# A change to a kernel

A Trainium2 kernel in raw Bass. Each change is traced through the code before it is run; then its result is given, and at the end why.

## The inputs

From the reference program:

~~~python
D_MODEL = 1024
BATCH = 1
SEQ = 1024
DEPTH = 1
GRID_W = 64
CTX_LEN = 256
D_MIX = D_MODEL
D_ATTN = D_MIX // 2
D_POOL = D_MIX - D_ATTN
MLA_HEADS = 4
QK_NOPE_DIM = 128
QK_ROPE_DIM = 64
QK_HEAD_DIM = QK_NOPE_DIM + QK_ROPE_DIM
V_HEAD_DIM = D_ATTN // MLA_HEADS
Q_LORA_RANK = 256
KV_LORA_RANK = 128
ROPE_AXIS_DIM = QK_ROPE_DIM // 2
ROPE_BASE = 10000.0
POOL_WINDOWS = (2, 4, 8, 16)
POOL_GROUPS = len(POOL_WINDOWS)
POOL_GROUP_DIM = D_POOL // POOL_GROUPS
Q_BLOCK = 128
NORM_EPS = 1e-6
OFF_CQ = 0
OFF_CKV = OFF_CQ + Q_LORA_RANK
OFF_KR = OFF_CKV + KV_LORA_RANK
OFF_GA = OFF_KR + QK_ROPE_DIM
OFF_PIN = OFF_GA + D_ATTN
OFF_GP = OFF_PIN + D_POOL
D_IN_PROJ = OFF_GP + D_POOL
DEPTH_2 = 2
N_EVEN = (DEPTH_2 + 1) // 2
N_ODD = DEPTH_2 // 2
CHUNK = 64
EPS = 1e-6
RET_HEADS = 4
RET_DV = D_MODEL // 2 // RET_HEADS
RET_DK = RET_DV
GLA_HEADS = 4
GLA_DV = D_MODEL // 2 // GLA_HEADS
GLA_DK = GLA_DV // 2
GLA_RANK = 16
GLA_TAU = 16.0
AB_IN = sum(AB_SIZES)
HGRN_DK = 128
def setup_inputs(seed=0):
    out = dict(first_inputs(seed))
    for name, value in second_inputs(seed + 1).items():
        if name != "x":
            out[name + "_2"] = value
    return out
def setup_inputs(seed=0):
    import zlib
    import numpy as np
    out = dict(_drawn_inputs(seed))
    spreads = {}
    factors = {'ctx': 6.634,
     'c_ctx': 3.5,
     'b_mod': 3.04,
     'q_lora_g': 8.0,
     'kv_lora_g': 6.098,
     'q_norm_g': 8.0,
     'k_norm_g': 8.0,
     'pool_scale': 2.733,
     'norm_mix_g_2': 2.807,
     'norm_ffn_g_2': 7.829,
     'final_norm_g_2': 8.098,
     'gla_b_a2_2': 3.723,
     'ret_norm_g_2': 21.721,
     'gla_norm_g_2': 8.0,
     'hgrn_lb_logits_2': 7.348,
     'hgrn_norm_g_2': 24.822}
    for name, (base, spread) in spreads.items():
        noise = np.random.default_rng([zlib.crc32(name.encode()), seed]).standard_normal(out[name].shape)
        drawn = base * np.exp(spread * noise) if base else spread * noise
        out[name] = __import__('jax').numpy.asarray(drawn.astype(out[name].dtype))
    for name, factor in factors.items():
        out[name] = (out[name] * factor).astype(out[name].dtype)
    return out
~~~

## The kernel

This version passes the check below. Parts that the changes do not touch are left out, as marked.

~~~python
import math
from contextlib import ExitStack, contextmanager
import numpy as np
import concourse.bass as bass
from concourse import mybir
P = 128
F32 = mybir.dt.float32
I32 = mybir.dt.int32
U32 = mybir.dt.uint32
ALU = mybir.AluOpType
ACT = mybir.ActivationFunctionType
AX = mybir.AxisListType
ds = bass.ds
D = 1024
T = 1024
CTX = 256
NT = T // P
NC_T = CTX // P
KD = D // P
HEADS = 4
NOPE, ROPE = 128, 64
QK = NOPE + ROPE
LORA_Q, LORA_KV = 256, 128
LR = LORA_Q + LORA_KV + ROPE
# ... lines 25 to 28 left out
FF_T = D_FF // P
# ... lines 30 to 36 left out
LEVELS = (64, 32, 16, 8, 4, 2, 1)
# ... lines 38 to 43 left out
def shape_constants():
# ... lines 45 to 63 left out
    right = [np.concatenate([np.arange(b + s, b + 2 * s) for b in range(0, P, 2 * s)]) for s in LEVELS]
# ... lines 65 to 68 left out
def stage(nc, name, *sems):
    handles = [nc.alloc_semaphore(f"{name}_{s}") for s in sems]
    with nc.Block() as block:
        yield (block, *handles)
    nc.clear_and_free_semaphores(handles)
    nc.all_engine_barrier()
# ... lines 75 to 77 left out
    def at(self, off, *shape):
        n = math.prod(shape)
        ap = self.t[:, off:off + n]
        if len(shape) == 2:
            return ap.rearrange("p (a b) -> p a b", a=shape[0])
        if len(shape) == 3:
            return ap.rearrange("p (a b c) -> p a b c", a=shape[0], b=shape[1])
        return ap
# ... lines 86 to 148 left out
def project(nc, g, name, K, groups, w_src, nb, wbufs, evac, early=(), then=None, early_sem=0):
    early_by = [(b + early_sem, g.n_early[b + early_sem]) for b in early]
    G = len(groups)
# ... lines 152 to 221 left out
def blocks_of(w, c0, width):
    v = w.rearrange("(k p) n -> p k n", p=P)
    return lambda n: v[:, :, ds(c0 + n * width, width)] if not isinstance(n, int) else v[:, :, c0 + n * width:c0 + (n + 1) * width]
def front_stage(nc, g, I):
    A = g.arena
# ... lines 227 to 230 left out
    w0, w1, w_lr = A.at(8192, KD, 512), A.at(12288, KD, 512), A.at(12288, KD, LR)
# ... lines 232 to 238 left out
    wq, wkv = A.at(39872, 2, HEADS * QK), A.at(41408, HEADS * 256)
# ... lines 240 to 245 left out
    W = T + PAD
    pt, s2, s4, inv = A.at(12288, 4, W), A.at(43584, W), A.at(44624, W), A.at(45664, T)
# ... lines 248 to 263 left out
        before = [min(FILL, n + n // 2) for n in (i, i + 1)]
# ... lines 265 to 269 left out
    with stage(nc, "front", *names) as (block, cvec, rest, x0, x1, x2, x3, x4, x5, x6, x7, x8, x9, m0, m1, m2, m3, m4, m5, m6, m7, m_gate, w_l, w_ga, w_gp, w_pin,
# ... lines 271 to 273 left out
        x_in, m_in, br_out = (x0, x1, x2, x3, x4, x5, x6, x7, x8, x9), (m0, m1, m2, m3, m4, m5, m6, m7), (br0, br1)
# ... lines 275 to 468 left out
        def _(dve):
# ... lines 470 to 552 left out
            def heads(t):
                both = (0, 1) if t < NT else (1,)
# ... lines 555 to 616 left out
        def _(act):
# ... lines 618 to 634 left out
            def take_low_rank(t):
                act.wait_ge(lr_mm, t + 1)
                bank = g.ps[:, 6 + t % 2, :]
# ... lines 638 to 690 left out
def attention_stage(nc, g, I):
    A = g.arena
# ... lines 693 to 698 left out
    ht = A.at(16384, KD, T)
# ... lines 700 to 966 left out
def project_one_reader(nc, g, name, K, groups, w_src, nb, wbufs, evac, early=(), write_after=None):
    G, NB = len(groups), 8
# ... lines 969 to 1014 left out
def ffn_stage(nc, g, I, xt):
    A = g.arena
    w_gate, w_up, w_down = (I[n].rearrange("a k n -> (a k) n") for n in ("ffn_w_gate_2", "ffn_w_up_2", "ffn_w_down_2"))
    wg, wu = blocks_of(w_gate, 0, P), blocks_of(w_up, 0, P)
    w_next = blocks_of(I["c_w_in_2"].rearrange("a k n -> (a k) n"), D, 512)
    buf = [w.rearrange("p k n -> p (k n)")[:, 0:KD * 2 * P].rearrange("p (k n) -> p k n", k=KD) for w in g.w]
    h, tmp, ht = A.at(24576, FF_T, T), A.at(47104, 4, 512), A.at(16384, KD, T)
# ... lines 1022 to 1024 left out
    K = FF_T // 2
    down_rows = w_down.rearrange("(k p) n -> p k n", p=P)
    PIECES = ((0, 4), (4, 8), (8, K))
    low = [A.at(10240, 4, 512), A.at(14336, 4, 512), A.at(8192, K - 8, 512)]
    high, spare = A.at(16384, K, 512), A.at(12288, 4, 512)
# ... lines 1030 to 1057 left out
    with stage(nc, "ffn", *names) as (block, w0, w1, mm, silu, hidden, b11, b21, b22, b12, b21_again, piece, piece_used, combined, summed, dn_done, xadded, root, xs_made, n_tr, n_taken):
# ... lines 1059 to 1178 left out
        def _(dve):
# ... lines 1180 to 1185 left out
            LEFT = {2: ((2, 1), (2, 2), ALU.add), 6: ((2, 1), (1, 1), ALU.subtract), 5: ((1, 1), (1, 2), ALU.add), 1: ((1, 1), (2, 2), ALU.add), 7: ((1, 2), (2, 2), ALU.subtract)}
            def sum_tokens(n, parts=((0, 8), (8, K))):
# ... lines 1188 to 1190 left out
                for k0, k1 in parts:
                    one, two, op = LEFT[m]
# ... lines 1193 to 1288 left out
def mixer_zero_stage(nc, g, I):
    A = g.arena
    w = I["ab_w_in_2"].rearrange("a k n -> (a k) n")
    w_ab = I["ab_w_out_2"].rearrange("a k n -> (a k) n")
    F, H, L, HALF = 2, HEADS, NLEV - 1, P // 2
# ... lines 1294 to 1297 left out
    ht = g.ht
    wb, wg, wo = [A.at(8192, KD, 512), A.at(12288, KD, 512)], [A.at(24576, KD, 512), A.at(28672, KD, 512)], [A.at(12288, KD, 512), A.at(8192, KD, 512)]
    QT, KT, KK, AV, BQ, BK, BV, LA = 0, 512, 1024, 1536, 2048, 2304, 2560, 3072
    z = g.z_dram
    by_chunk = z.rearrange("c p w -> p c w")
# ... lines 1303 to 1308 left out
    m1, m2 = A.at(48640, 512), A.at(41216, 512)
# ... lines 1310 to 1318 left out
    gate = [A.at(47104 + 1024 * b, D) for b in range(2)]
# ... lines 1320 to 1325 left out
    early = list(g.n_early)
# ... lines 1327 to 1354 left out
    with stage(nc, "m0", *names) as (block, consts, pos_in, w0, w1, wg0, wg1, wo0, wo1, mm, v_taken, ba_taken, b_taken, zed, ln_made, la_made,
# ... lines 1356 to 1360 left out
        w_in, wg_in, wo_in, z_in = (w0, w1), (wg0, wg1), (wo0, wo1), (z_in0, z_in1)
        v_out, b_out, la_out, q_out, t_out, k_out = (vout0, vout1), (bout0, bout1), (laout0, laout1), (qout0, qout1), (tout0, tout1), (kout0, kout1, kout2)
# ... lines 1363 to 1637 left out
        def _(dve):
# ... lines 1639 to 1695 left out
            def mid(c, s):
                left, _ = halves(G[c % 2], s)
                return left[:, :, :, s - 1:s].broadcast_to([P, F, P // (2 * s), s])
            def differences(c, m):
# ... lines 1700 to 1702 left out
                left, right = halves(e[lev % 2], s)
                V.tensor_tensor(left, mid(c, s), halves(G[c % 2], s)[0], ALU.subtract)
                V.tensor_tensor(right, halves(G[c % 2], s)[1], mid(c, s), ALU.subtract).then_inc(diff, 1)
            def queries(c, m):
                lev, s = level(c, m), LEVELS[m - 1]
                left, right = halves(e[lev % 2], s)
# ... lines 1709 to 1732 left out
            def decays(c):
                dve.wait_ge(z_in[c % 2], 16 * (c // 2 + 1))
                for f in range(F):
                    last = V.tensor_tensor_scan(G[c % 2][:, f, :], g.ones, part(c, LA, F, P)[:, f, :], 0.0, ALU.mult, ALU.add)
                last.then_inc(g_made, 1)
                dve.drain()
                if c:
                    dve.wait_ge(trk, c)
                V.tensor_tensor(ek, G[c % 2][:, :, P - 1:P].broadcast_to([P, F, P]), G[c % 2], ALU.subtract).then_inc(ekd, 1)
# ... lines 1742 to 1788 left out
            def take_x(t):
                dve.wait_ge(n1t, t + 1)
                V.tensor_tensor(ht[:, :, t * P:(t + 1) * P], g.ps[:, x_bank(t):x_bank(t) + 2, :].rearrange("p a (k t) -> p (a k) t", t=P), g.ffn_g[:, 0:8].unsqueeze(2).broadcast_to([P, KD, P]), ALU.mult).then_inc(ht_taken, 1)
# ... lines 1792 to 1798 left out
            for b in range(2):
                dve.wait_ge(v_out[b], 16 * 8)
                dve.wait_ge(t_out[b], 16 * 4)
            for c in range(NT + 2):
# ... lines 1803 to 1830 left out
                if c + 1 < NT:
                    decays(c + 1)
# ... lines 1833 to 1852 left out
        def _(act):
            def take_value(i):
                p = i if i < 8 else BVAL + i - 8
                act.wait_ge(mm, p + 1)
                if i >= 2:
                    act.wait_ge(v_out[i % 2], 16 * (i // 2))
                nc.scalar.activation(vs[i % 2], g.ps[:, p % 6, :], ACT.Copy).then_inc(v_taken, 1)
            def take_turned(s):
                act.wait_ge(turned, s + 1)
                if s < 8:
                    if s >= 2:
                        act.wait_ge(q_out[s % 2], 16 * (s // 2))
                    nc.scalar.activation(qts[s % 2], g.ps[:, 6 + s % 2, :], ACT.Copy).then_inc(tr_taken, 1)
                else:
                    if s >= 10:
                        act.wait_ge(t_out[s % 2], 16 * ((s - 8) // 2))
                    for h in range(H):
                        last = nc.scalar.activation(kts[s % 2][:, h * P:(h + 1) * P], g.ps[:, 6 + s % 2, h * P:(h + 1) * P], ACT.Copy, scale=1.0 / CHUNK_DECAY[h])
                    last.then_inc(tr_taken, 1)
            for i in range(8):
                take_value(i)
            for h in range(2):
                act.wait_ge(mm, BA + h + 1)
                nc.scalar.activation(bat[0:16, h * 512:(h + 1) * 512], g.ps[0:16, (BA + h) % 6, :], ACT.Copy).then_inc(ba_taken, 1)
            for i in range(8):
# ... lines 1878 to 1880 left out
                nc.scalar.activation(bqs[i % 2], g.ps[:, (BQK + i) % 6, :], ACT.Copy, scale=64 ** -0.5 if i < 4 else 1.0).then_inc(b_taken, 1)
# ... lines 1882 to 1885 left out
            for i in range(4):
# ... lines 1887 to 1889 left out
                nc.scalar.activation(ua[i % 2], ya[i % 2], ACT.Abs)
# ... lines 1891 to 1893 left out
                nc.scalar.activation(ua[i % 2], ua[i % 2], ACT.Ln, bias=1.0).then_inc(ln_made, 1)
            for s in range(16):
                take_turned(s)
                if s >= 14:
                    take_value(8 + s - 14)
# ... lines 1899 to 1920 left out
            for i in range(10, 16):
                take_value(i)
# ... lines 1923 to 1926 left out
            for b in range(3):
                act.wait_ge(k_out[b], 16 * key_stores(13 + (b + 2) % 3))
            for b in range(2):
                act.wait_ge(q_out[b], 16 * 4)
                act.wait_ge(t_out[b], 16 * 4)
            for c in range(NT + 2):
# ... lines 1933 to 1939 left out
                if before:
                    nc.scalar.activation(sq, ss, ACT.Sqrt, scale=1.0 / P, bias=g.eps[:, 0:1]).then_inc(root, 1)
                if last_but:
                    nc.scalar.activation(sq1, ss1, ACT.Sqrt, scale=1.0 / D, bias=g.eps[:, 0:1]).then_inc(root1, 1)
                if now:
# ... lines 1945 to 1948 left out
                    nc.scalar.activation(kd, g.ps[:, 2 * (turn_of(c, 3) % 2), 0:256].rearrange("p (f n) -> p f n", n=P), ACT.Copy).then_inc(kd_made, 1)
                    exps(c, 3)
                if before:
# ... lines 1952 to 1954 left out
                    nc.scalar.activation(ot[:, 0:4, :], g.ps[:, 4, :].rearrange("p (f n) -> p f n", n=P), ACT.Copy, scale=norm_r)
                    nc.scalar.activation(ot[:, 4:8, :], g.ps[:, 5, :].rearrange("p (f n) -> p f n", n=P), ACT.Copy, scale=norm_g).then_inc(ot_ready, 1)
                if now:
                    exps(c, 4)
                    exps(c, 5)
                    for n in range(2):
# ... lines 1961 to 1963 left out
                        nc.scalar.activation(gate[c % 2][:, n * 512:(n + 1) * 512], g.ps[:, 6 + n, :], ACT.Silu).then_inc(gate_made, 1)
# ... lines 1965 to 1971 left out
def layer_zero(nc, g, I):
    A = g.arena
    w_gate, w_up = I["ffn_w_gate_2"].rearrange("a k n -> (a k) n"), I["ffn_w_up_2"].rearrange("a k n -> (a k) n")
    g.first_up = [A.at(28672 + 2048 * b, KD, 2 * P) for b in range(2)]
    g.next_weights = lambda b, i: (g.first_up[b][:, :, i * P:(i + 1) * P], blocks_of((w_gate, w_up)[i], 0, P)(b))
# ... lines 1977 to 1979 left out
    ffn_stage(nc, g, I, g.ht)
    for b in range(2):
        g.n_early[b] += 16
def project_scalar(nc, g, name, K, groups, w_src, wbuf, evac, early=None):
    early_by = g.n_early[early] if early is not None else 0
    with stage(nc, name, "w", "mm", "ev") as (block, landed, mm, ev):
        @block.sync
        def _(sp):
            if early is None:
                sp.dma_start(wbuf, w_src(0)).then_inc(landed, 16)
        @block.tensor
        def _(pe):
            if early is None:
                pe.wait_ge(landed, 16)
            else:
                pe.wait_ge(g.early[early], early_by)
# ... lines 1996 to 2012 left out
def mixer_one_stage(nc, g, I):
    A = g.arena
    w = I["c_w_in_2"].rearrange("a k n -> (a k) n")
    w_c = I["c_w_out_2"].rearrange("a k n -> (a k) n")
# ... lines 2017 to 2027 stand in the diff
    lf, lk = A.at(47104, D), A.at(48128, F, P)
    x = [A.at(24576 + 1024 * b, D) for b in range(2)]
    G, Gk, eq, kc = ([A.at(26624 + 2048 * i + 1024 * b, F, P) for b in range(2)] for i in range(4))
    ek, kd = A.at(34816, F, P), A.at(35840, F, P)
# ... lines 2032 to 2036 left out
    gate = [A.at(18432 + 1024 * b, D) for b in range(2)]
# ... lines 2038 to 2045 left out
    cdiff = g.small.at(88, 8)
    by_chunk = "c p f t -> p c f t"
    x_out = g.moved[0]
    early = list(g.n_early)
    def halves(t, s):
        y = t.rearrange("p f (b u s) -> p f b u s", u=2, s=s)
        return y[:, :, :, 0, :], y[:, :, :, 1, :]
    def level(c, m):
        return L * c + m - 1
    def score_of(lev):
# ... lines 2056 to 2077 stand in the diff
            sp.dma_start(norm_col, I["hgrn_norm_g_2"].rearrange("a (p n) -> (a p) n", n=1)).then_inc(const_in, 16)
            sp.dma_start(wr, I["moe_router_2"].rearrange("a (k p) e -> p (a k) e", p=P)).then_inc(const_in, 16)
            for c in range(NT):
# ... lines 2081 to 2123 stand in the diff
                sp.dma_start(v[c], g.v_dram[c * P:(c + 1) * P, :]).then_inc(v_in[c], 16)
            for c in range(NT + 2):
                if c + 1 < NT:
                    sp.wait_ge(gk_made, c + 1)
                    sp.wait_ge(kc_made, c + 1)
                    sp.dma_start(lf, g.lf_dram[c + 1].rearrange("p f t -> p (f t)")).then_inc(lf_in, 16)
                    sp.dma_start(lk, g.lk_dram[c + 1]).then_inc(lk_in, 16)
                t = c - 2
                if t >= 0:
                    sp.wait_ge(xadded, 2 * t + 2)
                    sp.dma_start(g.x_dram[t * P:(t + 1) * P, :], x[t % 2]).then_inc(x_stored[t % 2], 16)
                    sp.wait_ge(xs_made, t + 1)
                    sp.dma_start(g.h_dram[t * P:(t + 1) * P, :], xs).then_inc(xs_st, 16)
                    if c < NT:
                        sp.wait_ge(n3t, t + 1)
                        sp.wait_ge(x_stored[t % 2], 16 * (t // 2 + 1))
                        sp.dma_start(x[c % 2], g.x_dram[c * P:(c + 1) * P, :]).then_inc(x_in[c % 2], 16)
                if c + 2 < NT:
                    sp.wait_ge(gg_done, 2 * c + 2)
                    sp.dma_start(hc[c % 2], g.ht_dram[c + 2]).then_inc(h_in[c % 2], 16)
                    sp.wait_ge(o_done, c + 1)
                    sp.dma_start(q[c % 2], g.q_dram[c + 2]).then_inc(q_in[c % 2], 16)
                    sp.dma_start(v[c % 2], g.v_dram[(c + 2) * P:(c + 3) * P, :]).then_inc(v_in[c % 2], 16)
# ... lines 2147 to 2150 left out
        def _(pe):
            def scores(c, i):
# ... lines 2153 to 2155 left out
                if i < 2:
                    pe.wait_ge(kc_made, c + 1)
                    pe.wait_ge(q_in[c % 2], 16 * (c // 2 + 1))
# ... lines 2159 to 2179 left out
            def gates(c, i):
                n, k0 = i // 2, i % 2 * 4
                if k0 == 0:
                    pe.wait_ge(h_in[c % 2], 16 * (c // 2 + 1))
                    pe.wait_ge(wg_in[n], 16)
                    if c >= 2:
                        pe.wait_ge(xadded, 2 * (c - 2) + n + 1)
                for k in range(k0, k0 + 4):
                    last = nc.tensor.matmul(g.ps[:, 6 + n, :], hc[c % 2][:, k, :], wg[n][:, k, :], start=(k == 0), stop=(k == KD - 1))
                if k0:
                    last.then_inc(gg_done, 1)
            def outputs(t, i):
                n, k0 = i // 2, i % 2 * 4
                if k0 == 0:
                    pe.wait_ge(ot_ready, t + 1)
                    pe.wait_ge(wc_in[n], 16)
# ... lines 2196 to 2199 left out
                for k in range(k0, k0 + 4):
                    last = nc.tensor.matmul(g.ps[:, 6 + n, :], ot[:, k, :], wc[n][:, k, :], start=(k == 0), stop=(k == KD - 1))
# ... lines 2202 to 2227 left out
            def out(c):
# ... lines 2229 to 2231 left out
                elif c == 1:
# ... lines 2233 to 2237 left out
                    to = g.ps[:, 4 + h // 4, (h % 4) * P:(h % 4 + 1) * P]
                    last = nc.tensor.matmul(to, st[:, h, :], v[c % 2][:, h * P:(h + 1) * P], start=True, stop=(c == 0))
                    if c:
                        last = nc.tensor.matmul(to, eq[c % 2][:, h, :], state[(c - 1) % 2][:, h, :], start=False, stop=True)
# ... lines 2242 to 2263 stand in the diff
                now, before, last_but = c < NT, 1 <= c <= NT, c >= 2
                if now:
                    scores(c, 0)
                    scores(c, 1)
# ... lines 2268 to 2310 left out
        def _(dve):
            V = nc.vector
            def mid(t, c, s):
                left, _ = halves(t, s)
                return left[:, :, :, s - 1:s].broadcast_to([P, F, P // (2 * s), s])
            def differences(c, m):
# ... lines 2317 to 2321 left out
                V.tensor_tensor(er[lev % 2].rearrange("p f (b s) -> p f b s", s=s), halves(G[c % 2], s)[1], mid(G[c % 2], c, s), ALU.subtract).then_inc(diff, 1)
            def queries(c, m):
                lev, s = level(c, m), LEVELS[m - 1]
                dve.wait_ge(ex, lev + 1)
                if m == 1:
                    dve.wait_ge(q_in[c % 2], 16 * (c // 2 + 1))
# ... lines 2328 to 2341 left out
            def decays(c):
                dve.wait_ge(lf_in, 16 * (c + 1))
                for f in range(F):
                    last = V.tensor_tensor_scan(G[c % 2][:, f, :], g.ones, lf[:, f * P:(f + 1) * P], 0.0, ALU.mult, ALU.add)
                last.then_inc(g_made, 1)
                dve.drain()
                dve.wait_ge(lk_in, 16 * (c + 1))
                V.tensor_tensor(Gk[c % 2], lk, G[c % 2], ALU.subtract).then_inc(gk_made, 1)
                dve.drain()
            def last_decays(c):
                if c:
                    dve.wait_ge(trk, c)
                V.tensor_tensor(ek, Gk[c % 2], G[c % 2][:, :, P - 1:P].broadcast_to([P, F, P]), ALU.add).then_inc(ekd, 1)
            def state_queries(c):
                dve.wait_ge(e1, c + 1)
                dve.wait_ge(q_in[c % 2], 16 * (c // 2 + 1))
# ... lines 2358 to 2369 left out
            def normed(t):
# ... lines 2371 to 2373 left out
                for a in range(2):
                    half = slice(a * 512, (a + 1) * 512)
                    dve.wait_ge(squared, 2 * t + a + 1)
                    V.tensor_tensor(og[:, half], g.ps[:, 4 + a, :], gate[t % 2][:, half], ALU.mult)
# ... lines 2378 to 2382 left out
            def residual(t, n):
                dve.wait_ge(co_done, 2 * t + n + 1)
                dve.wait_ge(x_in[t % 2], 16 * (t // 2 + 1))
# ... lines 2386 to 2393 left out
            def take_logits(t):
                dve.wait_ge(lg_done, t + 1)
                V.tensor_scalar(g.lg[:, t, :], g.ps[:, logit_bank(t), 0:NE], rs3, None, ALU.mult).then_inc(lg_taken, 1)
                dve.drain()
# ... lines 2398 to 2403 stand in the diff
            dve.drain()
            V.tensor_scalar(g.ln_lb, lm, -1.0, None, ALU.mult)
            V.tensor_tensor(g.ln_1lb, la, lm, ALU.subtract)
            dve.drain()
# ... lines 2408 to 2441 stand in the diff
                take_value(i)
            dve.wait_ge(k_out, 16 * F)
            dve.wait_ge(f_out, 16 * F)
            V.memset(st, 0.0)
# ... lines 2446 to 2452 stand in the diff
                if now:
                    queries(c, 1)
                if last_but:
                    residual(c - 2, 1)
# ... lines 2457 to 2479 left out
                if c + 1 < NT:
                    decays(c + 1)
# ... lines 2482 to 2485 left out
                if c + 1 < NT:
                    last_decays(c + 1)
# ... lines 2488 to 2504 left out
        def _(act):
            def exps(c, m):
                lev, s = level(c, m), LEVELS[m - 1]
                act.wait_ge(diff, lev + 1)
                left = halves(kl[lev % 2], s)[0]
                nc.scalar.activation(left, left, ACT.Exp)
# ... lines 2511 to 2538 left out
            def root_x():
                nc.scalar.activation(sq3, ss3, ACT.Sqrt, scale=1.0 / D, bias=g.eps[:, 0:1]).then_inc(root3, 1)
            def take_x(t, half=None):
                if half is None:
                    act.wait_ge(n3t, t + 1)
                    nc.scalar.activation(ht3, g.ps[:, x_bank(t):x_bank(t) + 2, :].rearrange("p a (f n) -> p (a f) n", n=P), ACT.Copy).then_inc(ht3_ready, 1)
                else:
                    act.wait_ge(n3t, t + half + 1)
                    act.wait_ge(lg_done, t)
                    nc.scalar.activation(ht3[:, 4 * half:4 * half + 4, :], g.ps[:, x_bank(t) + half, :].rearrange("p (f n) -> p f n", n=P), ACT.Copy).then_inc(ht3_ready, 1)
            act.wait_ge(bound, 1)
            nc.scalar.activation(lb_, la, ACT.Abs)
            act.drain()
            nc.scalar.activation(lb_, lb_, ACT.Exp, scale=-1.0)
# ... lines 2553 to 2586 stand in the diff
                if c == NT:
                    squares_x(c - 2)
                    act.drain()
                    root_x()
# ... lines 2591 to 2594 left out
                if before:
                    act.drain()
                    nc.scalar.activation(sq, ss, ACT.Sqrt, scale=1.0 / P, bias=g.eps_q[:, 0:1]).then_inc(root, 1)
# ... lines 2598 to 2601 left out
                if now:
# ... lines 2603 to 2606 left out
                    nc.scalar.activation(kd, g.ps[:, 2:4, :].rearrange("p a (f n) -> p (a f) n", n=P), ACT.Copy).then_inc(kd_made, 1)
                    exps(c, 3)
                if before:
# ... lines 2610 to 2612 left out
                    nc.scalar.activation(ot, g.ps[:, 4:6, :].rearrange("p a (f n) -> p (a f) n", n=P), ACT.Copy, scale=norm_col).then_inc(ot_ready, 1)
# ... lines 2614 to 2623 left out
                if now:
                    exps(c, 5)
                    for n in range(2):
# ... lines 2627 to 2629 left out
                        nc.scalar.activation(gate[c % 2][:, n * 512:(n + 1) * 512], g.ps[:, 6 + n, :], ACT.Silu).then_inc(gate_made, 1)
# ... lines 2631 to 2640 left out
def layer_one_mixer(nc, g, I):
    A = g.arena
    g.x, g.ht = A.at(0, NT, D), A.at(16384, KD, T)
# ... lines 2644 to 2647 left out
def router(nc, g, S, sems):
# ... lines 2649 to 2655 left out
    posf, col, block, w12 = S.at(720, C), S.at(736, C), S.at(752, C), S.at(768, NT, 2)
# ... lines 2657 to 2664 left out
    def on_gpsimd(pool):
        nc.gpsimd.iota(iota8, [[1, NE]], base=0, channel_multiplier=0, allow_small_or_imprecise_dtypes=True)
        pool.drain().then_inc(iotas, 1)
        nc.gpsimd.tensor_tensor(exclusive, g.tri, g.ones, ALU.subtract)
# ... lines 2669 to 2695 left out
    def on_vector(dve):
# ... lines 2697 to 2704 left out
        v.tensor_tensor(w12[:, :, 0], g.top[:, :, 1], g.top[:, :, 0], ALU.subtract).then_inc(exped, 1)
# ... lines 2706 to 2710 left out
        step(v.tensor_scalar(cc[:, NE:Q], cnt, float(UNIT), 0.0, ALU.subtract, ALU.max))
# ... lines 2712 to 2718 left out
        step(v.tensor_tensor(base, rank, second, ALU.subtract))
        step(v.tensor_reduce(place, ahead, AX.X, ALU.add))
        step(v.tensor_tensor(more, place[:, NE:Q], place[:, 0:NE], ALU.subtract))
# ... lines 2722 to 2731 left out
        step(v.tensor_scalar(block, block, MAGIC, None, ALU.subtract))
# ... lines 2733 to 2751 left out
def expert_stage(nc, g, I, A, x, grow, out):
# ... lines 2753 to 2771 left out
    sems = (*ROUTE, "xg0", "xg1", "xg2", "xg3", "u0", "u1", "d0", "d1", "xt_tr", "xt", "up", "sg", "hid", "dn", "yt", "yt_tr", "yg", "yout", "zero",
            "places", "begin", "x_home", "ye0", "ye1", "ye2", "ye3", "added", "all_out", *(f"late{t}" for t in range(NT)), "sum", "root", "ready", "out")
    with stage(nc, "moe", *sems) as (block, *handles):
        route, (xg0, xg1, xg2, xg3, u0, u1, d0, d1, x_turned, xt_ready, up_done, silu, hidden, dn_done, yt_ready, y_turned, yg_ready, y_out, zeroed, places, begin, x_home, ye0, ye1, ye2, ye3, added, all_out, l0, l1, l2, l3, l4, l5, l6, l7, summed, root, ready, stored) = handles[:len(ROUTE)], handles[len(ROUTE):]
# ... lines 2776 to 2845 left out
        def _(dve):
# ... lines 2847 to 2890 left out
            def early(i):
# ... lines 2892 to 3035 left out
    A = g.arena
# ... lines 3037 to 3041 left out
    A = g.arena
# ... lines 3043 to 3046 left out
    g.x, g.ht = A.at(0, NT, D), A.at(16384, KD, T)
# ... lines 3048 to 3055 left out
def program(nc, I, out):
    with ExitStack() as cx:
# ... lines 3058 to 3063 left out
        g.ps = psum
# ... lines 3065 to 3081 left out
        g.early, g.n_early = [nc.alloc_semaphore(f"early{b}") for b in range(2)], [0, 0]
# ... lines 3083 to 3085 left out
        g.ln_lb, g.ln_1lb = sb("ln_lb", KD)[:, :], sb("ln_1lb", KD)[:, :]
# ... lines 3087 to 3094 left out
        g.x_dram = nc.dram_tensor("x_dram", (T, D), F32).ap()
        g.ht_dram, g.lf_dram, g.lk_dram, g.q_dram = (nc.dram_tensor(f"{n}_dram", (NT, P, KD, P), F32).ap() for n in ("ht", "lf", "lk", "q"))
        g.v_dram = nc.dram_tensor("v_dram", (T, D), F32).ap()
# ... lines 3098 to 3109 left out
    arrays, I = {}, {}
# ... lines 3111 to 3113 left out
        I[name] = nc.dram_tensor(f"in_{name}", a.shape, mybir.dt.from_np(a.dtype), kind="ExternalInput").ap()
# ... lines 3115 to 3117 left out
~~~

## The check

Each version is built for the chip and then run in the instruction-level simulator with its race detector on. The run must end, and the outputs must be finite and agree with the reference within bounds. A version can fail by a data race, a semaphore race, a deadlock, NaN or inf, wrong values, a read of memory that it has not written, or a refusal by the build. The simulator fills memory that was never written with NaN and refuses most reads of bytes that still belong to an earlier tile.

## Change 1, to the kernel above

~~~diff
--- before.py
+++ after.py
@@ -2017,11 +2017,16 @@
     F, H, L, HALF = KD, KD, NLEV - 1, P // 2
     S = L + 2
     ht, wb = A.at(16384, KD, T), [A.at(8192, KD, 512), A.at(12288, KD, 512)]
-    wg = [A.at(0, KD, 512), A.at(4096, KD, 512)]
-    wc = wb
+    wv = [A.at(0, KD, 512), A.at(4096, KD, 512)]
+    wg, wc = wb, wv
+    GROUPS = F
+    s1, s2, s3, s4 = (A.at(40960 + 2048 * i, 4, 512) for i in range(4))
+    a11, a12, a21, a22 = ht[:, 0:4, 0:512], ht[:, 4:8, 0:512], ht[:, 0:4, 512:T], ht[:, 4:8, 512:T]
+    both = [[A.at(24576 + 2048 * b + 1024 * a, T) for a in range(2)] for b in range(2)]
+    p1 = A.at(28672, 512)
+    t1, t2, t4 = (A.at(29184 + 512 * i, 4, P) for i in range(3))
     u1, y0, u2, lfo, lko = (A.at(35840 + 1024 * i, T) for i in range(5))
-    qo = [A.at(24576 + 512 * i, 512) for i in range(4)]
-    vo = [A.at(27648, 512), A.at(28160, 512), A.at(29696, 512), A.at(30208, 512)]
+    vo = [A.at(31744, 512), A.at(32256, 512), A.at(33792, 512), A.at(34304, 512)]
     q = [A.at(40960 + 1024 * b, F, P) for b in range(2)]
     v = [A.at(43008 + 1024 * b, D) for b in range(2)]
     hc = [A.at(45056 + 1024 * b, KD, P) for b in range(2)]
@@ -2056,22 +2061,27 @@
         return S * (lev // L) + lev % L + 2
     def x_bank(t):
         return 4 if t < NT - 2 else 2
+    def gate_of(n):
+        return wb[0][:, :, n % 4 * P:(n % 4 + 1) * P]
+    def rise_of(n):
+        return wb[1][:, :, n % 4 * P:(n % 4 + 1) * P]
+    def feature(m):
+        return m // 2 + 4 * (m % 2)
     def logit_bank(t):
         return 4 if t < NT - 2 else 0
-    names = ("const_in", "ht_out", "wg0", "wg1", "w0", "w1", "wc0", "wc1", "mm", "bound", "bounds", "ln1", "y_made", "f_taken", "ln2", "lf_made",
-             "k_out", "f_out", "q_taken", "qout0", "qout1", "qout2", "qout3", "v_taken", "vout0", "vout1", "vout2", "vout3",
+    names = ("const_in", "ht_out", "wg0", "wg1", "w0", "w1", "wc0", "wc1", "wq", "s_made", "t_made", "pm", "p1_made", "taken", "mm", "bound", "bounds", "ln1", "y_made", "f_taken", "ln2", "lf_made",
+             "k_out", "f_out", "q_taken", "q_out", "v_taken", "vout0", "vout1", "vout2", "vout3",
              "lf_in", "lk_in", "q_in0", "q_in1", "v_in0", "v_in1", "h_in0", "h_in1", "x_in0", "x_in1", "zeroed",
              "g_made", "gk_made", "e1", "kc_made", "ekd", "ek_made", "eq_made", "sc", "picked", "diff", "ex", "ql_made", "trk", "kd_made", "kdv", "updated",
              "o_done", "squared", "root", "og_made", "ot_tr", "ot_ready", "gg_done", "gate_made", "co_done", "xadded", "root3", "xs_made", "n3t", "ht3_ready", "lg_done", "lg_taken", "x_st0", "x_st1", "xs_st", "wr_made")
-    with stage(nc, "m1", *names) as (block, const_in, ht_out, wg0, wg1, w0, w1, wc0, wc1, mm, bound, bounds, ln1, y_made, f_taken, ln2, lf_made,
-                                     k_out, f_out, q_taken, qout0, qout1, qout2, qout3, v_taken, vout0, vout1, vout2, vout3,
+    with stage(nc, "m1", *names) as (block, const_in, ht_out, wg0, wg1, w0, w1, wc0, wc1, wq, s_made, t_made, pm, p1_made, taken, mm, bound, bounds, ln1, y_made, f_taken, ln2, lf_made,
+                                     k_out, f_out, q_taken, q_out, v_taken, vout0, vout1, vout2, vout3,
                                      lf_in, lk_in, q_in0, q_in1, v_in0, v_in1, h_in0, h_in1, x_in0, x_in1, zeroed,
                                      g_made, gk_made, e1, kc_made, ekd, ek_made, eq_made, sc, picked, diff, ex, ql_made, trk, kd_made, kdv, updated,
                                      o_done, squared, root, og_made, ot_tr, ot_ready, gg_done, gate_made, co_done, xadded, root3, xs_made, n3t, ht3_ready, lg_done, lg_taken, x_st0, x_st1, xs_st, wr_made):
         wg_in, w_in, wc_in = (wg0, wg1), (w0, w1), (wc0, wc1)
-        q_out, v_out = (qout0, qout1, qout2, qout3), (vout0, vout1, vout2, vout3)
+        v_out = (vout0, vout1, vout2, vout3)
         q_in, v_in, h_in, x_in, x_stored = (q_in0, q_in1), (v_in0, v_in1), (h_in0, h_in1), (x_in0, x_in1), (x_st0, x_st1)
-        first_col = (D, D + 512, 0, 512, 2 * D, 2 * D + 512)
         @block.sync
         def _(sp):
             sp.dma_start(mask[:, 0:P + L * HALF], I["half_mask"]).then_inc(const_in, 16)
@@ -2081,43 +2091,51 @@
                 sp.dma_start(g.ht_dram[c].rearrange("p k t -> p k t"), ht[:, :, c * P:(c + 1) * P]).then_inc(ht_out, 16)
             sp.wait_ge(x_out, 16 * NT)
             for n in range(2):
-                sp.dma_start(wg[n], blocks_of(w, 3 * D, 512)(n)).then_inc(wg_in[n], 16)
-            for n in range(6):
-                for j in range(8):
-                    i = n % 2 * 8 + j
-                    if n < 2:
-                        if i % 2:
-                            f = i // 2
-                            sp.wait_ge(f_taken, f + 1)
-                            sp.dma_start(g.lk_dram.rearrange(by_chunk)[:, :, f, :], lko.rearrange("p (c t) -> p c t", t=P)).then_inc(k_out, 16)
-                            sp.wait_ge(lf_made, f + 1)
-                            sp.dma_start(g.lf_dram.rearrange(by_chunk)[:, :, f, :], lfo.rearrange("p (c t) -> p c t", t=P)).then_inc(f_out, 16)
-                    elif n < 4:
-                        f, h = i // 2, i % 2
-                        sp.wait_ge(q_taken, i + 1)
-                        sp.dma_start(g.q_dram.rearrange(by_chunk)[:, 4 * h:4 * h + 4, f, :], qo[i % 4].rearrange("p (c t) -> p c t", t=P)).then_inc(q_out[i % 4], 16)
-                    else:
-                        sp.wait_ge(v_taken, i + 1)
-                        sp.dma_start(g.v_dram[j * P:(j + 1) * P, (n - 4) * 512:(n - 3) * 512], vo[i % 4]).then_inc(v_out[i % 4], 16)
-                if n + 2 < 6:
-                    sp.wait_ge(mm, 8 * (n + 1))
-                    sp.dma_start(wb[n % 2], blocks_of(w, first_col[n + 2], 512)(0)).then_inc(w_in[n % 2], 16)
-                else:
-                    sp.wait_ge(mm, 8 * (n + 1))
-                    sp.dma_start(wc[n % 2], blocks_of(w_c, 0, 512)(n - 4)).then_inc(wc_in[n % 2], 16)
-                if n == 1:
+                sp.dma_start(wv[n], blocks_of(w, 2 * D, 512)(n)).then_inc(w_in[n], 16)
+            def next_columns(n):
+                sp.wait_ge(pm, 7 * (n + 1))
+                for b in range(2):
+                    sp.dma_start(wb[b][:, :, n * P:(n + 1) * P], blocks_of(w, 512 * b + n * P, P)(0)).then_inc(wq, 16)
+            def store_keys(m):
+                sp.wait_ge(f_taken, m + 1)
+                sp.dma_start(g.lk_dram.rearrange(by_chunk)[:, :, feature(m), :], lko.rearrange("p (c t) -> p c t", t=P)).then_inc(k_out, 16)
+            def store_decays(m):
+                sp.wait_ge(lf_made, m + 1)
+                sp.dma_start(g.lf_dram.rearrange(by_chunk)[:, :, feature(m), :], lfo.rearrange("p (c t) -> p c t", t=P)).then_inc(f_out, 16)
+            next_columns(0)
+            for n in range(1, 5):
+                if n > 1:
+                    store_decays(2 * n - 3)
+                store_keys(2 * n - 2)
+                store_decays(2 * n - 2)
+                store_keys(2 * n - 1)
+                if n < 4:
+                    next_columns(n)
+            store_decays(F - 1)
+            for i in range(F):
+                if i == 6:
+                    sp.wait_ge(pm, 7 * GROUPS)
                     sp.wait_ge(f_out, 16 * F)
                     sp.wait_ge(k_out, 16 * F)
                     sp.dma_start(lf, g.lf_dram[0].rearrange("p f t -> p (f t)")).then_inc(lf_in, 16)
                     sp.dma_start(lk, g.lk_dram[0]).then_inc(lk_in, 16)
-                if n == 3:
-                    for b in range(4):
-                        sp.wait_ge(q_out[b], 16 * 4)
-                    sp.wait_ge(ht_out, 16 * NT)
-                    for c in range(2):
-                        sp.dma_start(q[c], g.q_dram[c]).then_inc(q_in[c], 16)
-                        sp.dma_start(hc[c], g.ht_dram[c]).then_inc(h_in[c], 16)
-                        sp.dma_start(x[c], g.x_dram[c * P:(c + 1) * P, :]).then_inc(x_in[c], 16)
+                sp.wait_ge(q_taken, i + 1)
+                sp.dma_start(g.q_dram.rearrange(by_chunk)[:, :, feature(i), :], both[i // 2 % 2][i % 2].rearrange("p (c t) -> p c t", t=P)).then_inc(q_out, 16)
+            for n in range(2):
+                sp.dma_start(wg[n], blocks_of(w, 3 * D, 512)(n)).then_inc(wg_in[n], 16)
+            sp.wait_ge(q_out, 16 * F)
+            sp.wait_ge(ht_out, 16 * NT)
+            for c in range(2):
+                sp.dma_start(q[c], g.q_dram[c]).then_inc(q_in[c], 16)
+                sp.dma_start(hc[c], g.ht_dram[c]).then_inc(h_in[c], 16)
+                sp.dma_start(x[c], g.x_dram[c * P:(c + 1) * P, :]).then_inc(x_in[c], 16)
+            for n in range(2):
+                for j in range(8):
+                    i = 8 * n + j
+                    sp.wait_ge(v_taken, i + 1)
+                    sp.dma_start(g.v_dram[j * P:(j + 1) * P, n * 512:(n + 1) * 512], vo[i % 4]).then_inc(v_out[i % 4], 16)
+                sp.wait_ge(mm, 8 * (n + 1))
+                sp.dma_start(wc[n], blocks_of(w_c, 0, 512)(n)).then_inc(wc_in[n], 16)
             for b in range(4):
                 sp.wait_ge(v_out[b], 16 * 4)
             for c in range(2):
@@ -2242,22 +2260,41 @@
                 last.then_inc(o_done, 1)
             for b in range(2):
                 pe.wait_ge(g.early[b], early[b])
-            for n in range(6):
+            def product(n, bank, left, right):
+                for k in range(4):
+                    last = nc.tensor.matmul(g.ps[:, 4 * (n % 2) + bank, :], right[:, k, :], left[:, k, :], start=(k == 0), stop=(k == 3))
+                last.then_inc(pm, 1)
+            for n in range(GROUPS):
+                gate, rise = gate_of(n), rise_of(n)
+                if n >= 4:
+                    pe.wait_ge(wq, 32 * (n - 3))
                 if n >= 2:
-                    pe.wait_ge(w_in[n % 2], 16 * (n // 2))
+                    pe.wait_ge(taken, 6 * (n - 2) + 4)
+                product(n, 0, a11, gate[:, 0:4, :])
+                if n >= 2:
+                    pe.wait_ge(taken, 6 * (n - 1))
+                product(n, 2, a12, gate[:, 4:8, :])
+                pe.wait_ge(t_made, 2 * n + 1)
+                product(n, 1, s2, t2)
+                pe.wait_ge(s_made, 1)
+                product(n, 3, s3, rise[:, 0:4, :])
+                pe.wait_ge(p1_made, n + 1)
+                product(n, 0, s1, t1)
+                pe.wait_ge(taken, 6 * n + 2)
+                pe.wait_ge(t_made, 2 * n + 2)
+                product(n, 1, a22, t4)
+                pe.wait_ge(taken, 6 * n + 1)
+                product(n, 2, s4, rise[:, 4:8, :])
+            for n in range(2):
+                pe.wait_ge(w_in[n], 16)
                 for j in range(8):
                     i = 8 * n + j
-                    if 8 <= i < 24:
-                        pe.wait_ge(f_taken, (i - 8) // 2 + 1)
-                    elif 24 <= i < 40:
-                        pe.wait_ge(q_taken, i - 23)
-                    elif i >= 40:
-                        pe.wait_ge(v_taken, i - 39)
+                    if i < 8:
+                        pe.wait_ge(taken, 6 * (GROUPS - 1) if j < 4 else 6 * GROUPS)
+                    else:
+                        pe.wait_ge(v_taken, i - 7)
                     for k in range(KD):
-                        if n < 4:
-                            last = nc.tensor.matmul(g.ps[:, j, :], wb[n % 2][:, k, j // 2 * P:(j // 2 + 1) * P], ht[:, k, j % 2 * 512:(j % 2 + 1) * 512], start=(k == 0), stop=(k == KD - 1))
-                        else:
-                            last = nc.tensor.matmul(g.ps[:, j, :], ht[:, k, j * P:(j + 1) * P], wb[n % 2][:, k, :], start=(k == 0), stop=(k == KD - 1))
+                        last = nc.tensor.matmul(g.ps[:, j, :], ht[:, k, j * P:(j + 1) * P], wv[n][:, k, :], start=(k == 0), stop=(k == KD - 1))
                     last.then_inc(mm, 1)
             pe.wait_ge(v_taken, 16)
             for c in range(NT + 2):
@@ -2398,6 +2435,27 @@
                 V.max(g.top[:, t, :], g.lg[:, t, :])
                 dve.drain()
                 V.max_index(g.top_i[:, t, :], g.top[:, t, :], g.lg[:, t, :])
+            def weights_a(n):
+                gate, rise = gate_of(n), rise_of(n)
+                if n < 4:
+                    for b in range(2):
+                        dve.wait_ge(g.early[b], early[b])
+                else:
+                    dve.wait_ge(wq, 32 * (n - 3))
+                V.tensor_tensor(t1, rise[:, 0:4, :], gate[:, 0:4, :], ALU.subtract)
+                dve.drain()
+                V.tensor_tensor(t2, rise[:, 4:8, :], t1, ALU.subtract)
+                V.tensor_tensor(rise[:, 0:4, :], rise[:, 4:8, :], rise[:, 0:4, :], ALU.subtract).then_inc(t_made, 1)
+            def weights_b(n):
+                dve.drain()
+                V.tensor_tensor(t4, gate_of(n)[:, 4:8, :], t2, ALU.subtract).then_inc(t_made, 1)
+            V.tensor_tensor(s1, a21, a22, ALU.add)
+            dve.drain()
+            V.tensor_tensor(s2, s1, a11, ALU.subtract)
+            weights_a(0)
+            V.tensor_tensor(s3, a11, a21, ALU.subtract)
+            V.tensor_tensor(s4, a12, s2, ALU.subtract).then_inc(s_made, 1)
+            weights_b(0)
             V.tensor_tensor(la, g.lb[:, 0:8], g.lb[:, 8:16], ALU.subtract).then_inc(bound, 1)
             dve.wait_ge(bound, 2)
             V.scalar_tensor_tensor(lm, la, 0.0, lc, ALU.max, ALU.add)
@@ -2408,34 +2466,74 @@
             V.tensor_tensor(cdiff, g.ln_1lb, g.ln_lb, ALU.subtract).then_inc(bounds, 1)
             dve.wait_ge(const_in, 48)
             V.tensor_tensor(wr, wr, g.ffn_g[:, 8:16].unsqueeze(2).broadcast_to([P, KD, NE]), ALU.mult).then_inc(wr_made, 1)
-            def forget_a(f):
-                both = g.ps[:, 2 * f % 8:2 * f % 8 + 2, :].rearrange("p a t -> p (a t)")
-                dve.wait_ge(ln1, f + 1)
-                V.scalar_tensor_tensor(y0, both, 0.0, u1, ALU.min, ALU.subtract).then_inc(y_made, 1)
-                dve.drain()
-                if f:
-                    dve.wait_ge(k_out, 16 * f)
-                V.scalar_tensor_tensor(lko, y0, g.ln_1lb[:, f:f + 1], both, ALU.add, ALU.subtract).then_inc(f_taken, 1)
-            def forget_b(f):
-                if f:
-                    dve.wait_ge(f_out, 16 * f)
+            def forget_a(m):
+                f, pre = feature(m), both[m // 2 % 2][m % 2]
+                dve.wait_ge(ln1, m + 1)
+                V.scalar_tensor_tensor(y0, pre, 0.0, u1, ALU.min, ALU.subtract).then_inc(y_made, 1)
+                dve.drain()
+                if m:
+                    dve.wait_ge(k_out, 16 * m)
+                V.scalar_tensor_tensor(lko, y0, g.ln_1lb[:, f:f + 1], pre, ALU.add, ALU.subtract).then_inc(f_taken, 1)
+            def forget_b(m):
+                f = feature(m)
+                if m:
+                    dve.wait_ge(f_out, 16 * m)
                 V.tensor_scalar(lfo, y0, g.ln_1lb[:, f:f + 1], g.ln_lb[:, f:f + 1], ALU.add, ALU.max)
                 dve.drain()
-                dve.wait_ge(ln2, f + 1)
+                dve.wait_ge(ln2, m + 1)
                 V.tensor_tensor(lfo, lfo, u2, ALU.add).then_inc(lf_made, 1)
-            for f in range(F + 1):
-                if f:
-                    forget_b(f - 1)
-                if f < F:
-                    forget_a(f)
-            decays(0)
-            last_decays(0)
+            for n in range(GROUPS):
+                one, two = both[n % 2]
+                low, high = slice(0, 512), slice(512, T)
+                def bank(j):
+                    return g.ps[:, 4 * (n % 2) + j, :]
+                dve.drain()
+                if n >= 6:
+                    dve.wait_ge(q_out, 16 * 2 * (n - 5))
+                dve.wait_ge(p1_made, n + 1)
+                dve.wait_ge(pm, 7 * n + 2)
+                V.tensor_tensor(one[:, low], p1, bank(2), ALU.add).then_inc(taken, 1)
+                dve.wait_ge(pm, 7 * n + 3)
+                V.tensor_tensor(two[:, low], p1, bank(1), ALU.add).then_inc(taken, 1)
+                dve.drain()
+                dve.wait_ge(pm, 7 * n + 4)
+                V.tensor_tensor(one[:, high], two[:, low], bank(3), ALU.add).then_inc(taken, 1)
+                if 1 <= n <= 4:
+                    if n > 1:
+                        forget_b(2 * n - 3)
+                    dve.drain()
+                    forget_a(2 * n - 2)
+                dve.drain()
+                dve.wait_ge(pm, 7 * n + 5)
+                V.tensor_tensor(two[:, high], one[:, high], bank(0), ALU.add)
+                V.tensor_tensor(two[:, low], two[:, low], bank(0), ALU.add).then_inc(taken, 1)
+                if n + 1 < GROUPS:
+                    weights_a(n + 1)
+                dve.drain()
+                dve.wait_ge(pm, 7 * n + 6)
+                V.tensor_tensor(one[:, high], one[:, high], bank(1), ALU.add).then_inc(taken, 1)
+                if n + 1 < GROUPS:
+                    weights_b(n + 1)
+                dve.wait_ge(pm, 7 * n + 7)
+                V.tensor_tensor(two[:, low], two[:, low], bank(2), ALU.add).then_inc(taken, 1)
+                if 1 <= n <= 4:
+                    forget_b(2 * n - 2)
+                    dve.drain()
+                    forget_a(2 * n - 1)
+                if n == 4:
+                    dve.drain()
+                    forget_b(F - 1)
             def take_value(i):
-                dve.wait_ge(mm, 33 + i)
+                dve.wait_ge(mm, i + 1)
                 if i >= 4:
                     dve.wait_ge(v_out[i % 4], 16 * (i // 4))
                 V.tensor_copy(vo[i % 4], g.ps[:, i % 8, :]).then_inc(v_taken, 1)
-            for i in range(6):
+            for i in range(3):
+                take_value(i)
+            dve.wait_ge(q_out, 16 * F)
+            decays(0)
+            last_decays(0)
+            for i in range(3, 6):
                 take_value(i)
             state_queries(0)
             for i in range(6, 16):
@@ -2446,7 +2544,7 @@
             V.memset(kl[0], 0.0)
             V.memset(kl[1], 0.0)
             dve.drain()
-            dve.wait_ge(mm, 48)
+            dve.wait_ge(mm, 16)
             differences(0, 1)
             for c in range(NT + 2):
                 now, before, last_but = c < NT, 1 <= c <= NT, c >= 2
@@ -2553,34 +2651,49 @@
             act.drain()
             nc.scalar.activation(lc, lb_, ACT.Ln, bias=1.0).then_inc(bound, 1)
             act.wait_ge(bounds, 1)
-            for f in range(F + 1):
-                if f < F:
-                    act.wait_ge(mm, 2 * f + 2)
-                    if f:
-                        act.wait_ge(y_made, f)
-                    nc.scalar.activation(u1, g.ps[:, 2 * f % 8:2 * f % 8 + 2, :].rearrange("p a t -> p (a t)"), ACT.Abs)
-                if f:
-                    act.wait_ge(y_made, f)
-                    if f >= 2:
-                        act.wait_ge(lf_made, f - 1)
-                    nc.scalar.activation(u2, y0, ACT.Abs, bias=cdiff[:, f - 1:f])
+            def take_first(n):
+                act.wait_ge(pm, 7 * n + 1)
+                if n:
+                    act.wait_ge(taken, 6 * (n - 1) + 2)
+                nc.scalar.activation(p1, g.ps[:, 4 * (n % 2), :], ACT.Copy).then_inc(p1_made, 1)
+            def forgets(m):
+                if m < F:
+                    act.wait_ge(taken, 6 * (m // 2) + 5 + m % 2)
+                    if m:
+                        act.wait_ge(y_made, m)
+                    nc.scalar.activation(u1, both[m // 2 % 2][m % 2], ACT.Abs)
+                if m:
+                    act.wait_ge(y_made, m)
+                    if m >= 2:
+                        act.wait_ge(lf_made, m - 1)
+                    nc.scalar.activation(u2, y0, ACT.Abs, bias=cdiff[:, feature(m - 1):feature(m - 1) + 1])
                 act.drain()
-                if f < F:
+                if m < F:
                     nc.scalar.activation(u1, u1, ACT.Exp, scale=-1.0)
-                if f:
+                if m:
                     nc.scalar.activation(u2, u2, ACT.Exp, scale=-1.0)
                 act.drain()
-                if f:
+                if m:
                     nc.scalar.activation(u2, u2, ACT.Ln, bias=1.0).then_inc(ln2, 1)
-                if f < F:
+                if m < F:
                     nc.scalar.activation(u1, u1, ACT.Ln, bias=1.0).then_inc(ln1, 1)
+            def queries_of(n):
+                for a in range(2):
+                    act.wait_ge(taken, 6 * n + 5 + a)
+                    q_pre = both[n % 2][a]
+                    nc.scalar.activation(q_pre, q_pre, ACT.Silu).then_inc(q_taken, 1)
+            for n in range(GROUPS):
+                take_first(n)
+                if 1 <= n <= 4:
+                    forgets(2 * n - 2)
+                    forgets(2 * n - 1)
+                if n == 4:
+                    forgets(F)
+                if n >= 5:
+                    queries_of(n - 1)
+            queries_of(GROUPS - 1)
             chunk_exps(0)
             key_exps(0)
-            for i in range(16):
-                act.wait_ge(mm, 17 + i)
-                if i >= 4:
-                    act.wait_ge(q_out[i % 4], 16 * (i // 4))
-                nc.scalar.activation(qo[i % 4], g.ps[:, i % 8, :], ACT.Silu).then_inc(q_taken, 1)
             exps(0, 1)
             for c in range(NT + 2):
                 now, before, last_but = c < NT, 1 <= c <= NT, c >= 2
~~~

### Trace

1. Hunks in order.
- Layout: `wv` takes 0..8192, `wg, wc = wb, wv`; `s1..s4` at 40960..49152, `both` at 24576..28672, `p1` at 28672, `t1,t2,t4` at 29184..30720, `vo` moved; `qo` dropped.
- Names: `wq, s_made, t_made, pm, p1_made, taken` added; four `qout` semaphores become one `q_out`; `first_col` dropped.
- sync: `wv` loads, `next_columns`, key and decay stores, query stores, then loads of `wg`, `q`, `hc`, `x`, value stores, `wc`.
- tensor: seven products per group over banks 4*(n%2)+0..3, then 16 value tiles over banks 0..7.
- vector: `s` sums, `weights_a/b`, combinations, forget gates by `m`, values.
- `mm` wait 48 becomes 16. scalar: `take_first`, `forgets`, `queries_of`.

2. Is the algebra right? With B11, B21 the halves of `gate` and B12, B22 of `rise`: `t1`=B12-B11, `t2`=B22-t1, and `rise[:, 0:4, :]` becomes B22-B12. `t4`=B21-t2, the negated usual term. `one` low is P1+P2, `two` low P1+S2T2, `one` high adds S3T3, `two` high adds S1T1, `one` high then adds A22*t4 with the sign already turned, and `two` low adds S1T1 and S4*B22. These are the four blocks of the product. `feature(m)` maps m=2n to n and 2n+1 to n+4, matching `one` and `two`. Values are sound.

3. Does reuse of PSUM banks hold? For n=2, bank 0 is written after `pe.wait_ge(taken, 6 * (n - 2) + 4)`=4, past both reads of S1T1 in group 0. Banks 1, 2 and 3 follow `taken` 6. Inside a group, bank 0 is rewritten after `p1_made`, bank 1 after `taken` 6n+2, bank 2 after 6n+1. Value tiles: j<4 need 42, j≥4 need 48, and tile 8 onward needs `v_taken`. Each bank has its wait.

4. Are `t1`, `t2`, `t4`, `p1` overwritten too soon? `weights_a(n+1)` follows the wait for `pm` 7n+5, so products 3 and 5, which read `t2` and `t1`, are done. `weights_b(n+1)` follows 7n+6, the product with `t4`. `p1` is rewritten after `act.wait_ge(taken, 6 * (n - 1) + 2)`, its second reader. Drains separate the dependent vector steps: t1 to t2, s1 to s2, t2 to t4. Closed.

5. Deadlock? In group n=1, vector runs `forget_a(0)` (ln1 1 from `forgets(0)`, which needs `taken` 5), later `forget_b(0)` (ln2 1 from `forgets(1)`, needing y_made 1 and `taken` 6), then `forget_a(1)` with k_out 16 from `store_keys(0)`. sync emits `store_keys(0)`, `store_decays(0)`, `store_keys(1)`, then `next_columns(1)` at pm 14. In n=4, `forgets(8)` needs y_made 8 and lf_made 7, and vector's last `forget_b(7)` receives ln2 8. Values: vector takes 0..2 and then waits `q_out` 128, while the tensor engine fills eight banks without needing a take. The query stores need nothing after that wait. No cycle.

6. Space overlaps. `lf` and `lk` lie on `s4`, loaded after `pm` 56. `q`, `v`, `hc` lie on `s1..s3` and `x` on `both[0]`; `q`, `hc`, `x` follow `q_out` 128, and `v` comes later still. G[0] lies on `both[1]`, written after `dve.wait_ge(q_out, 16 * F)`. `wg` overwrites `wb` after `pm` 56; `wc[n]` overwrites `wv[n]` after `mm` 8(n+1). `wv` overwrites 0..8192 after `x_out`. Offsets at lines 2032 to 2036 are left out.

7. Can the waits on `wq` be met by the wrong transfers? `next_columns(n)` waits `pm` 7(n+1) and issues two DMAs, each `.then_inc(wq, 16)`. The readers are `dve.wait_ge(wq, 32 * (n - 3))`, first reached as `weights_a(4)` inside group 3, and the same wait on tensor at n=4. Before `next_columns(1)` sync waits on f_taken, lf_made and `pm` 14; none follows from `wq`. By the time vector reaches `weights_a(4)`, after `pm` 26, transfers n=0, 1 and 2 have all been enabled (`pm` 7, 14, 21; the key and decay stores between were released in groups 1 and 2). So up to six DMAs, worth 96, may be in flight on one semaphore, with a wait for 32 on it.

8. Does the common sync queue save it? The Trainium skill's DMA page says completion is not FIFO per issuing engine, and that when DMAs in flight share one semaphore, a count can be filled by a later one's early engine completions; it asks for one semaphore per in-flight slot. Hence 32 can be made partly of `next_columns(1)` or (2) increments while columns 0 have not landed, and `weights_a(4)` would read old or partial columns of `wb`. Nothing printed waits for `wq` between the issues. The k_out chain does not cover it either, since a later DMA's completion says nothing of these writes.

9. Is `q_out` alike? At n=6 vector waits `q_out` 32, meaning both stores from group 4. `queries_of(5)` needs `taken` 35 and 36, from group 5, and `take_first(6)` needs `pm` 43, whose product needs only `taken` 28 and `wq` 96. So stores 2 and 3 can be issued before the wait at n=6 passes, and their increments can fill its count. `both[0]` could then be overwritten while store 0 or 1 reads it. The removed code had rotated four semaphores for these stores. By contrast `k_out` is serial: `forget_a(m)` waits 16*m before f_taken m+1 releases the next store. The `q_out` waits for 128 are totals and safe.

10. Weighing. Algebra, banks, scratch reuse and ordering hold on the printed lines. Two semaphores have partial waits that several unordered DMA increments can meet: `wq` from group 3 on, then `q_out` at group 6. The `wq` one is met first and is structural, independent of how the timing falls. It also opens a possible data race on `wb`, but the ambiguous wait is the root. The forecast is a semaphore race on `wq`.

Verdict before the run: it fails with a semaphore race (chance of passing: 12 in 100).

### Result

The version failed with a semaphore race.

~~~text
SemaphoreRace: SP (I-9061) increments semaphore 132:m1_q_out from 32 to 48 and is not ordered after DVE (I-11514)'s wait for it >= 32, which can be met by SP (I-9057) (incremented it to 16), SP (I-9059) (incremented it to 32) and also by SP (I-9059) (incremented it to 32) and this update: on hardware the wait may pass after either.
~~~

## Trying a fix

Step 9 found this: DVE (I-11514) is the group 6 wait for q_out 32, and SP (I-9061), the third query store's 32 to 48, is unordered. SP must await each stored pair before the next; step 7's wq has the same slip and gets the like wait.

~~~diff
--- before.py
+++ after.py
@@ -2095,4 +2095,6 @@
             def next_columns(n):
                 sp.wait_ge(pm, 7 * (n + 1))
+                if n:
+                    sp.wait_ge(wq, 32 * n)
                 for b in range(2):
                     sp.dma_start(wb[b][:, :, n * P:(n + 1) * P], blocks_of(w, 512 * b + n * P, P)(0)).then_inc(wq, 16)
@@ -2121,4 +2123,6 @@
                     sp.dma_start(lk, g.lk_dram[0]).then_inc(lk_in, 16)
                 sp.wait_ge(q_taken, i + 1)
+                if i >= 2:
+                    sp.wait_ge(q_out, 16 * (i - i % 2))
                 sp.dma_start(g.q_dram.rearrange(by_chunk)[:, :, feature(i), :], both[i // 2 % 2][i % 2].rearrange("p (c t) -> p c t", t=P)).then_inc(q_out, 16)
             for n in range(2):
~~~

Stores 2 and 3 now follow both increments that the wait for 32 counts, and stores 4 and 5 follow the four behind 64. Each `wq` pair likewise follows the pairs before it. The new waits concern only transfers already issued by sync, so they add no cycle, semaphore or memory. What remains is a fault hidden behind the first, most likely where the moved `vo` tiles overlap later buffers or in left-out lines. Chance of passing: 82 in 100.

The patched version passed the check.

The pass confirms the cure for `q_out`; the patched version was not run on a chip. Sync now holds each pair of query stores until the earlier pairs have landed, which gives up their overlap. The try's "SP must await each stored pair" is too strong: a semaphore per `both` buffer, at the stores and the vector waits, would also do and keep it. No run tested the `wq` wait alone, so its need is not proven.

## Why change 1 failed

The Trainium skill's DMA page gives the rule: DMAs in flight on one semaphore can fill each other's count. A further DMA increment is safe only when it is ordered after the wait, or after the increments which the wait counted. The kernel before the change kept to it with four semaphores, `q_out[i % 4]`.

A chip would be exposed too: by that page, group 6 could overwrite `both[0]` while store 0 or 1 still reads it (not run).

The trace in hindsight. The forecast rested on the wrong semaphore. Step 9 had traced the reported pair and decides the case.

Step 10 is false in "The forecast is a semaphore race on `wq`". Step 9 is loose in "needs only `taken` 28 and `wq` 96": ahead of that product on the tensor queue, group 5 already waits for `taken` 32, which changes nothing.

Step 8 goes too far in "a later DMA's completion says nothing of these writes". By the Trainium skill's DMA page, an increment lands only after every earlier write of its engine, and 128-partition transfers use all 16 engines. `store_keys(0)` is issued after `next_columns(0)`, and `next_columns(1)` waits for `f_taken` 2, which vector posts after `k_out` 16. That chain likely orders the `wq` pairs too, against step 7's "up to six DMAs". The first run reported nothing on `wq`, so the added `wq` wait in the patched version may be redundant. Step 6 left unseen offsets open.

To carry over. When a change merges rotating DMA semaphores into one, check for each wait below the total whether a later DMA on that semaphore can be issued before the wait has passed and before the transfers it counts have landed. If it can, its increments can stand in for an earlier transfer's.
